# A change to a kernel

A Trainium2 kernel in raw Bass. Each change is traced through the code before it is run; then its result is given, and at the end why.

## The inputs

From the reference program:

~~~python
D_MODEL = 1024
BATCH = 1
SEQ = 512
DEPTH = 1
DEC_BATCH = 8
DEC_SEQ = 4
PAST_LEN = 2048
PAGE_SIZE = 128
HEAD_DIM = 64
POOL_WINDOWS = (2, 4, 8, 16)
POOL_GROUP = D_MODEL // 16
POOL_WIDTH = POOL_GROUP * len(POOL_WINDOWS)
POOL_BUF = max(POOL_WINDOWS) - 1
NSA_HEADS = D_MODEL // 128
NSA_KV_HEADS = 2
NSA_HPG = NSA_HEADS // NSA_KV_HEADS
NSA_WIDTH = NSA_HEADS * HEAD_DIM
KV_WIDTH = 2 * NSA_KV_HEADS * HEAD_DIM
CMP_BLOCK = 32
CMP_STRIDE = 16
SLC_BLOCK = 64
SLC_TOPK = 16
WINDOW = 512
SEL_Q_BLOCK = 32
WIN_Q_BLOCK = 128
MEM_TOKENS = 256
MEM_HEADS = 4
MEM_WIDTH = MEM_HEADS * HEAD_DIM
NUM_BUCKETS = 32
MAX_DISTANCE = 128
N_EXPERTS = 32
TOP_K = 4
D_FF = D_MODEL
SWIGLU_ALPHA = 1.702
SWIGLU_LIMIT = 7.0
MOE_BLOCK = 64
N_BRANCH = 3
EPS = 1e-6
IN_SPLITS = (POOL_WIDTH, NSA_WIDTH, MEM_WIDTH, KV_WIDTH, KV_WIDTH, KV_WIDTH, 3 * NSA_HEADS, N_BRANCH * D_MODEL)
D_IN = sum(IN_SPLITS)
SCALE = HEAD_DIM ** -0.5
kernel_name = "hybrid_pool_nsa_memxattn_moe_step"
~~~

The reference program's inputs, by name, type and shape:

~~~text
x_prompt: float32 [1, 512, 1024]
x_sample: float32 [8, 4, 1024]
cache_cmp_kv: float32 [1, 160, 128, 2, 2, 64]
cache_slc_kv: float32 [1, 160, 128, 2, 2, 64]
cache_win_kv: float32 [1, 8, 512, 2, 2, 64]
cache_mem_kv: float32 [1, 8, 256, 2, 4, 64]
state_pool: float32 [1, 8, 15, 256]
page_table: int32 [8, 16]
mem_prompt: float32 [1, 256, 1024]
rel_bias: float32 [32, 8]
norm1_g: float32 [1, 1024]
w_in: float32 [1, 1024, 4888]
nsa_qk_norm: float32 [1, 4, 64]
mem_qk_norm: float32 [1, 2, 64]
cmp_w: float32 [1, 2, 32, 64, 64]
cmp_pe: float32 [1, 2, 32, 64]
pool_w: float32 [1, 4, 64, 64]
pool_scale: float32 [1, 256]
mem_norm_g: float32 [1, 1024]
w_mem_kv: float32 [1, 1024, 512]
w_up_pool: float32 [1, 256, 1024]
w_up_nsa: float32 [1, 512, 1024]
w_up_mem: float32 [1, 256, 1024]
w_out: float32 [1, 1024, 1024]
norm2_g: float32 [1, 1024]
router_w: float32 [1, 1024, 32]
router_b: float32 [1, 32]
w_gu: float32 [1, 32, 1024, 2048]
b_gu: float32 [1, 32, 2048]
w_down: float32 [1, 32, 1024, 1024]
b_down: float32 [1, 32, 1024]
~~~

## The kernel

This version passes the check below. Parts that the changes do not touch are left out, as marked.

~~~python
import math
from contextlib import ExitStack
import numpy as np
import concourse.bass as bass
from concourse import mybir
F32 = mybir.dt.float32
BF16 = mybir.dt.bfloat16
I32 = mybir.dt.int32
U32 = mybir.dt.uint32
ALU = mybir.AluOpType
ACT = mybir.ActivationFunctionType
AX = mybir.AxisListType.X
# ... lines 13 to 17 left out
NT = 5
ROWS = [128, 128, 128, 128, 32]
KD = D // 128
# ... lines 21 to 36 left out
WTOK = 1560
# ... lines 38 to 55 left out
def shape_constants():
# ... lines 57 to 72 left out
    c["c_before"] = np.triu(np.ones((128, 128), np.float32), 1)
# ... lines 74 to 126 left out
def lay_out(a):
# ... lines 128 to 138 left out
    f["w_tok"] = np.concatenate([q, w[:, qm0:c0], w[:, s0:s0 + 128], w[:, w0:w0 + 128], w[:, c0:s0],
# ... lines 140 to 191 left out
def build_program(nc, i, o, stop_after=99):
    ctx = ExitStack()
    with ctx:
        of_phase = []
        def sem(name):
            of_phase.append(nc.alloc_semaphore(name=name))
            return of_phase[-1]
# ... lines 199 to 207 left out
        psum = ctx.enter_context(nc.psum_tensor("psum", [128, 8, 512], F32))
# ... lines 209 to 222 left out
        def bank(b, n=1):
            return psum[:, b] if n == 1 else psum[:, b:b + n]
        ident = take(128)
        ones = take(128)
# ... lines 227 to 231 left out
        sumsq, root, rinv = take(8), take(8), take(8)
# ... lines 233 to 238 left out
        hT = take(KD, NTOK)
        gates = take(NT, 24)
        oT_at = cursor[0]
        oT_nsa = take(4, NTOK)
        oT_mem = take(2, NTOK)
        oT_pool = take(2, NTOK)
        tail_base = cursor[0]
        qT = take(4, NTOK)
        qmT = take(2, NTOK)
        ksT = take(NTOK)
        kwT = take(NTOK)
        kmT = take(2, MEM)
        v_slc = take(NT, 128)
        v_win = take(NT, 128)
        zm = take(2, 512)
        kcT = take(NS + 1, 128)
        v_cmp = take(NS + 1, 128)
        phase_base = cursor[0]
        mT = take(KD, MEM)
        w_tok = take(KD, WTOK)
        w_mem = take(KD, 512)
        w_u_at = cursor[0]
        w_u = take(KD, 256)
        mem = take(2, D)
        xT = take(2, D)
        zt = arena[:, oT_at:oT_at + 2 * WTOK].rearrange("p (b n) -> p b n", b=2)
        zsq = take(D)
        gain_rows = take(1408)
        ss16, rt16, ri16 = take(16), take(16), take(16)
# ... lines 268 to 274 stand in the diff
        table = [arena[:, a:a + BIASL] for a in at_words]
        scr_desc = scratch("scr_desc", [8, 128 * BIASL])
        cursor[0] = phase_base
        page_row = take(NS * PAGES, dt=U32)
        after_pages = cursor[0]
        u_prompt = take(2, 16 + NP_TOK)
        u_sample = take(2, NS, 16 + TS)
        sum_a = take(2, 16 + NP_TOK)
        sum_b = take(2, 16 + NP_TOK)
        ssum_a = take(2, NS, 16 + TS)
        ssum_b = take(2, NS, 16 + TS)
        dT = take(2, NTOK)
        inv_count = take(2, NP_TOK)
        w_pool = take(2, 128)
        hist = take(256)
        u_rows = take(2, 256)
        u_new = take(2, NS * TS)
        early_base = cursor[0]
        gain_kc = take(128)
        w_cmp = take(2, 8, 128)
        pe_cmp = take(2, 8, 2)
        sub_rows = take(2, ROWF)
        early_end = cursor[0]
        assert early_end <= w_u_at
        s_cw = lasting("s_cw")
        s_pg = sem("s_pg")
        s_ix = sem("s_ix")
        page_list = sub_rows[:, 1, 0:NS * PAGES].bitcast(I32)
        s_sub = [lasting(f"s_sub{n}") for n in range(3)]
        s_subw = [lasting(f"s_subw{n}") for n in range(3)]
        s_const = sem("s_const")
        s_gain = sem("s_gain")
        s_rel, s_rp = sem("s_rel"), sem("s_rp")
# ... lines 308 to 313 stand in the diff
        s_pool = sem("s_pool")
        s_root = sem("s_root")
        s_gc = sem("s_gc")
        s_xT = [sem(f"s_xT{n}") for n in range(7)]
        s_xn = sem("s_xn")
        s_fix = sem("s_fix")
        s_tp = sem("s_tp")
        s_hT = sem("s_hT")
        s_zp = sem("s_zp")
        s_ze = sem("s_ze")
        s_sq = sem("s_sq")
        s_ss = sem("s_ss")
        s_rt = sem("s_rt")
        s_zn = sem("s_zn")
        s_vc = sem("s_vc")
        s_gn = sem("s_gn")
        s_zo = [sem(f"s_zo{n}") for n in range(2)]
        s_mo = sem("s_mo")
        s_tq = sem("s_tq")
        s_te = sem("s_te")
        s_cp = sem("s_cp")
        s_up = sem("s_up")
        s_ue = sem("s_ue")
        s_pl = sem("s_pl")
        s_uz = sem("s_uz")
        s_ht = sem("s_ht")
        s_he = sem("s_he")
        s_uo = sem("s_uo")
        s_dT = sem("s_dT")
# ... lines 343 to 354 left out
        rows_of = lambda n: ROWS[n] if n < NT else 128
        src = lambda n: x[0:rows_of(n), n, :] if n < NT else mem[:, n - NT, :]
        dstT = lambda n: hT[:, :, 128 * n:128 * n + rows_of(n)] if n < NT else mT[:, :, 128 * (n - NT):128 * (n - NT) + 128]
# ... lines 358 to 374 left out
        def bf16_parts(link, pool, parts, rest, part_f32):
            for part in range(3):
                q = slice(32 * part, 32 * part + 32)
# ... lines 378 to 386 left out
        SP_PAGES, ACT_PAGES, POOL_PAGES = range(0, 7), range(7, 10), range(10, PAGES)
        def load_page(eng, dst, table, s, pg, sem):
            at = PAGES * s + pg
            first = eng.value_load(page_row[0:1, at:at + 1], min_val=0, max_val=n_rows - 128)
            eng.dma_start(dst, i[table][bass.ds(first, 128)]).then_inc(sem, 16)
        def gather_page(pool, dst, table, s, pg, sem):
            at = PAGES * s + pg
            pool.indirect_dma_start(dst, None, i[table], bass.IndirectOffsetOnAxis(page_row[:, at:at + 1], 0)).then_inc(sem, 16)
        def load_sub(eng, s, pgs):
            for pg in pgs:
                load_page(eng, page_of(sub_buf(s), pg), "cache_cmp", s, pg, s_sub[s % 3])
        def gather_sub(pool, s):
            for pg in POOL_PAGES:
                gather_page(pool, page_of(sub_buf(s), pg), "cache_cmp", s, pg, s_subw[s % 3])
        with nc.Block() as block:
            @block.sync
            def _(sp):
                def load_x(n):
                    r = rows_of(n)
                    from_ = i["x_all"][128 * n:128 * n + r] if n < NT else i["mem"][128 * (n - NT):128 * (n - NT) + 128]
                    sp.dma_start(src(n), from_).then_inc(s_x[n], 16)
                def load_turned(n):
                    r = rows_of(n)
                    if n >= 2:
                        sp.wait_ge(s_hT, n - 1)
                    sp.dma_start(xT[:, n % 2, 0:KD * r], i["x_turned"][n, :, 0:KD * r]).then_inc(s_xT[n], 16)
                w = i["w_tok"].rearrange("(k p) n -> p k n", p=128)
                def load_w_tok(c):
                    a, b = CH[c]
# ... lines 416 to 422 stand in the diff
                load_x(1)
                load_turned(1)
                load_w_tok(1)
                for part in range(3):
                    sp.dma_start(rel_rest[32 * part:32 * part + 32], i["rel_bias"]).then_inc(s_rel, 16)
                for c in range(2, 4):
                    load_w_tok(c)
                sp.dma_start(gain_rows, i["gain_rows"].partition_broadcast(128).rearrange("p a n -> p (a n)")
                             ).then_inc(s_gain, 16)
                for n in range(2, 7):
                    load_x(n)
                for n in range(2, 4):
                    load_turned(n)
                sp.dma_start(w_mem, i["w_mem"].rearrange("(k p) n -> p k n", p=128)).then_inc(s_wmem, 16)
                sp.dma_start(w_u, i["w_u"].rearrange("(k p) n -> p k n", p=128)).then_inc(s_wmem, 16)
                sp.dma_start(desc_b[0:97].bitcast(I32), i["c_dist_desc"]).then_inc(s_oh, 16)
                sp.dma_start(asc_b[0:97].bitcast(I32), i["c_dist_asc"]).then_inc(s_oh, 16)
                sp.dma_start(out_ws[:, 0:508], i["cache_win"][:, 4:512]).then_inc(s_cp, 16)
                sp.dma_start(out_ps[:, 0:11], i["state_pool"][:, 4:15]).then_inc(s_cp, 16)
                load_turned(4)
                for n in range(NT):
                    r = ROWS[n]
                    z = zt[0:r, n % 2]
                    sp.wait_ge(s_zn, n + 1)
                    sp.wait_ge(s_ze, 4 * n + 4)
                    if n < 4:
                        oc, os_, ow = tok_rows(out_cp, n), tok_rows(out_sp, n), tok_rows(out_wp, n)
                        sp.dma_start(ow[:, 0:128], z[:, 896:1024]).then_inc(s_zo[n % 2], 16)
                        sp.dma_start(ow[:, 128:256], z[:, 1408:1536]).then_inc(s_zo[n % 2], 16)
# ... lines 452 to 462 left out
                sp.dma_start(out_mp.rearrange("(m p) c -> p m c", p=128), zm).then_inc(s_mo, 16)
                sp.wait_ge(s_zp, 22)
                sp.dma_start(page_list, i["page_list"].partition_broadcast(128).rearrange("p a n -> p (a n)")).then_inc(s_pg, 16)
                sp.dma_start(inv_count, i["c_inv_count"].rearrange("p (k t) -> p k t", k=2)).then_inc(s_pl, 16)
                sp.dma_start(w_pool, i["w_pool"].rearrange("k p n -> p k n")).then_inc(s_pl, 16)
                sp.dma_start(hist[0:120], i["state_pool"].rearrange("s t c -> (s t) c")).then_inc(s_pl, 16)
                sp.dma_start(w_cmp, i["w_cmp"].rearrange("p (c j m) -> p c j m", c=2, j=8)).then_inc(s_cw, 16)
                sp.dma_start(pe_cmp, i["pe_cmp"].rearrange("p (c j r) -> p c j r", c=2, j=8)).then_inc(s_cw, 16)
                sp.dma_start(gain_kc, i["gain_rows"][:, 1280:1408].partition_broadcast(128)
                             .rearrange("p a n -> p (a n)")).then_inc(s_cw, 16)
                sp.wait_ge(s_ix, 1)
                load_sub(sp, 0, range(0, 10))
                for h in range(NH):
                    if h in BY_DVE:
                        sp.wait_ge(s_td, BY_DVE.index(h) + 1)
                    else:
                        sp.wait_ge(s_ta, by_act(h))
                    sp.dma_start(scr_desc[h].rearrange("(p m) -> p m", p=128), table[h]).then_inc(s_tw, 16)
                    load_sub(sp, 1, range(h + h // 3, h + 1 + (h + 1) // 3) if h < 7 else range(9, 10))
                sp.wait_ge(s_he, 4)
                sp.dma_start(out_pp, u_rows[0:15, 0]).then_inc(s_uo, 16)
                sp.dma_start(out_ps[:, 11:15], u_rows[0:32, 1]).then_inc(s_uo, 16)
                sp.wait_ge(s_zo[0], 16 * 15)
                sp.wait_ge(s_zo[1], 16 * 10)
                sp.wait_ge(s_mo, 16)
                sp.wait_ge(s_cp, 32)
                sp.wait_ge(s_uo, 32)
                sp.wait_ge(s_tw, 16 * NH)
            @block.scalar
# ... lines 492 to 498 stand in the diff
                    act.activation(root[0:r, n:n + 1], sumsq[0:r, n:n + 1], ACT.Sqrt, bias=eps[0:r],
                                   scale=1.0 / D).then_inc(s_root, 1)
                def evacuate(n):
                    r = ROWS[n]
                    if n >= 2:
                        act.wait_ge(s_zo[n % 2], 80 * (n // 2))
                        act.wait_ge(s_tq, 2 * n - 2)
                        act.wait_ge(s_vc, n - 1)
                    if n == NT - 1:
                        act.wait_ge(s_zp, 4 * n + 3)
                        for j in range(4):
                            ins = act.activation(zt[0:r, n % 2, 384 * j:384 * j + 384], bank(2)[32 * j:32 * j + 32, 0:384], ACT.Copy)
                            if j:
                                ins.then_inc(s_ze, 1)
                    for c, (a, b) in enumerate(CH):
                        if n == NT - 1 and c < 3:
                            continue
                        act.wait_ge(s_zp, 4 * n + c + 1)
                        if n == 0:
                            act.wait_ge(s_xn, 1)
                            act.activation(zt[0:r, 0, a:b], bank(2 + c)[0:r, 0:b - a], ACT.Copy, scale=rinv[0:r, 0:1]).then_inc(s_ze, 1)
                        else:
                            act.activation(zt[0:r, n % 2, a:b], bank(2 + c)[0:r, 0:b - a], ACT.Copy).then_inc(s_ze, 1)
                def evacuate_mem(m):
                    act.wait_ge(s_zp, 21 + m)
                    act.activation(zm[:, m], bank(2 + m), ACT.Copy).then_inc(s_ze, 1)
                def roots(n):
                    r = rows_of(n)
                    act.wait_ge(s_ss, n + 1)
                    act.activation(rt16[0:r], ss16[0:r], ACT.Sqrt, bias=eps[0:r], scale=1.0 / HD).then_inc(s_rt, 1)
                def heads_out(n):
                    r = ROWS[n]
                    t = slice(128 * n, 128 * n + r)
                    act.wait_ge(s_tq, 2 * n + 1)
                    act.activation(qT[:, :, t], bank(6)[:, 0:4 * r].rearrange("p (a b) -> p a b", a=4), ACT.Copy,
                                   scale=QSCALE).then_inc(s_te, 1)
                    act.wait_ge(s_tq, 2 * n + 2)
                    b7 = bank(7)[:, 0:4 * r].rearrange("p (a b) -> p a b", a=4)
                    act.activation(qmT[:, :, t], b7[:, 0:2], ACT.Copy, scale=QSCALE).then_inc(s_te, 1)
                    act.activation(ksT[:, t], b7[:, 2], ACT.Copy).then_inc(s_te, 1)
                    act.activation(kwT[:, t], b7[:, 3], ACT.Copy).then_inc(s_te, 1)
                def keys_out(m):
# ... lines 541 to 548 stand in the diff
                    if n >= 2:
                        heads_out(n - 2)
                for m in range(2):
                    evacuate_mem(m)
                    roots(NT + m)
                    heads_out(NT - 2 + m)
                for m in range(2):
                    keys_out(m)
                def table_out(h):
                    act.wait_ge(s_tb, h + 1)
                    act.activation(table[h], table_psum(h), ACT.Copy).then_inc(s_ta, 1)
                act.wait_ge(s_uz, 1)
                for k in range(2):
                    act.wait_ge(s_up, 2 * k + 1)
                    act.activation(u_prompt[:, k, 16:16 + HALF], bank(2 + 2 * k)[:, 0:HALF], ACT.Copy).then_inc(s_ue, 1)
                    if k == 0:
                        act.wait_ge(s_bc, 1)
                        act.activation(bias_cmp_p.rearrange("p h m -> p m h"),
                                       bank(0)[:, 0:8 * SHIFTS].rearrange("p (m h) -> p m h", h=8), ACT.Copy).then_inc(s_bce, 1)
                    act.wait_ge(s_up, 2 * k + 2)
                    b = bank(3 + 2 * k)
                    act.activation(u_prompt[:, k, 16 + HALF:], b[:, 0:NP_TOK - HALF], ACT.Copy).then_inc(s_ue, 1)
                    act.activation(u_sample[:, k, :, 16:], b[:, NP_TOK - HALF:HALF].rearrange("p (s t) -> p s t", t=TS),
                                   ACT.Copy).then_inc(s_ue, 1)
                    act.activation(u_new[:, k], b[:, NP_TOK - HALF:HALF], ACT.Copy).then_inc(s_ue, 1)
                    for h in (1, 3, 4) if k == 0 else (5, 6, 7):
                        table_out(h)
                for k in range(2):
                    act.wait_ge(s_ht, k + 1)
                    act.activation(u_sample[:, k, :, 1:16], bank(6 + k)[:, 0:120].rearrange("p (s t) -> p s t", t=15),
                                   ACT.Copy).then_inc(s_he, 1)
                act.wait_ge(s_ht, 3)
                act.activation(u_rows[0:15, 0], bank(0)[0:15, 0:256], ACT.Copy).then_inc(s_he, 1)
                act.wait_ge(s_ht, 4)
                act.activation(u_rows[0:32, 1], bank(1)[0:32, 0:256], ACT.Copy).then_inc(s_he, 1)
                for h in range(2):
                    for k in range(2):
                        act.wait_ge(s_pp, 2 * h + k + 1)
                        act.activation(oT_pool[:, k, h * HALF:(h + 1) * HALF], bank(2 + 2 * k + h)[:, 0:HALF], ACT.Copy,
                                       scale=psc[:, k:k + 1]).then_inc(s_po, 1)
            @block.vector
            def _(dve):
                link = linked(dve, s_dve, [0])
                dve.memset(ones, 1.0).then_inc(s_ones, 1)
                dve.memset(eps, EPS).then_inc(s_ones, 1)
                dve.memset(rel_parts[96:97], NEG).then_inc(s_r97, 1)
                def norm(n):
# ... lines 596 to 606 stand in the diff
                    dve.tensor_tensor(dstT(n), xT[:, n % 2].rearrange("p (k t) -> p k t", k=KD),
                                      g1c.unsqueeze(2).to_broadcast([128, KD, 128]), ALU.mult).then_inc(s_hT, 1)
# ... lines 609 to 626 stand in the diff
                    heads = 16 if n < NT else 4
                    z = zt[0:r, n % 2, 0:D] if n < NT else zm[:, n - NT, 0:256]
                    g = gain_rows[0:r, 0:D] if n < NT else gain_rows[0:r, D:D + 256]
                    zh = z.rearrange("p (h d) -> p h d", d=HD)
                    dve.wait_ge(s_sq, n + 1)
                    dve.tensor_reduce(ss16[0:r, 0:heads], zsq[0:r, 0:heads * HD].rearrange("p (h d) -> p h d", d=HD),
                                      AX, ALU.add).then_inc(s_ss, 1)
                    dve.wait_ge(s_rt, n + 1)
                    link(dve.reciprocal(ri16[0:r, 0:heads], rt16[0:r, 0:heads]))
# ... lines 636 to 654 stand in the diff
                dve.wait_ge(s_zp, 22)
                dve.memset(u_prompt[:, :, 0:16], 0.0).then_inc(s_uz, 1)
                dve.wait_ge(s_rp, 12)
                dve.wait_ge(s_r97, 1)
                dve.tensor_copy(rel97[0:97], rel_parts[0:97].unsqueeze(2).to_broadcast([97, 8, 128])).then_inc(s_r97, 1)
                dve.wait_ge(s_pg, 16)
                dve.tensor_scalar(page_row, page_list, float(PAGE), cols[:, 0:1], ALU.mult, ALU.add).then_inc(s_ix, 1)
                for h in BY_DVE:
                    dve.wait_ge(s_tb, h + 1)
                    dve.tensor_copy(table[h], table_psum(h)).then_inc(s_td, 1)
                dve.wait_ge(s_pl, 48)
                dve.wait_ge(s_uz, 1)
                us, sa, sb_ = u_sample, ssum_a, ssum_b
                W = 16 + NP_TOK
                WS = 16 + TS
                for k in range(2):
                    u, a, b = u_prompt[:, k], sum_a[:, k], sum_b[:, k]
                    dve.wait_ge(s_ue, 4 * k + 4)
                    link(dve.tensor_tensor(a[:, 1:W], u[:, 1:W], u[:, 0:W - 1], ALU.add))
                    link(dve.tensor_tensor(b[:, 3:W], a[:, 3:W], a[:, 1:W - 2], ALU.add))
                    if k:
                        link(dve.tensor_tensor(a[:, 7:W], b[:, 7:W], b[:, 3:W - 4], ALU.add))
                        link(dve.tensor_tensor(b[:, 15:W], a[:, 15:W], a[:, 7:W - 8], ALU.add))
                    link(dve.tensor_copy(a[64:128, 16:W], b[64:128, 16:W]))
                    link(dve.tensor_tensor(a[:, 16:W], a[:, 16:W], inv_count[:, k], ALU.mult))
                    dve.tensor_tensor(dT[:, k, 0:NP_TOK], a[:, 16:W], u[:, 16:W], ALU.subtract).then_inc(s_dT, 1)
                dve.wait_ge(s_he, 2)
                for k in range(2):
                    x_, y_, z_ = us[:, k], sa[:, k], sb_[:, k]
# ... lines 684 to 691 left out
                    for h in range(2):
                        q = slice(64 * h, 64 * h + 64)
                        link(dve.tensor_scalar(z_[q, :, 16:WS], y_[q, :, 16:WS], 1.0 / (2, 4, 8, 16)[2 * k + h], None, ALU.mult))
                    dve.tensor_tensor(dT[:, k, NP_TOK:].rearrange("p (s t) -> p s t", t=TS), z_[:, :, 16:WS],
                                      x_[:, :, 16:WS], ALU.subtract).then_inc(s_dT, 1)
            @block.gpsimd
            def _(pool):
                pool.wait_ge(s_rel, 48)
                bf16_parts(linked(pool, s_rp, [0]), pool, rel_parts, rel_rest, rel_part)
                for n in range(NT + 2):
                    r = rows_of(n)
                    if n:
                        pool.wait_ge(s_ss, n)
                    if n == 0:
                        pool.wait_ge(s_root, 7)
                    if n < NT:
                        pool.wait_ge(s_ze, 4 * n + 2)
                        z = zt[0:r, n % 2, 0:D]
                        pool.tensor_tensor(zsq[0:r], z, z, ALU.mult).then_inc(s_sq, 1)
                        pool.wait_ge(s_ze, 4 * n + 3)
                        pool.tensor_copy(v_slc[0:r, n], zt[0:r, n % 2, 1280:1408])
                        pool.tensor_copy(v_win[0:r, n], zt[0:r, n % 2, 1408:1536]).then_inc(s_vc, 1)
                    else:
                        pool.wait_ge(s_ze, 16 + n)
                        z = zm[:, n - NT, 0:256]
                        pool.tensor_tensor(zsq[:, 0:256], z, z, ALU.mult).then_inc(s_sq, 1)
                pool.wait_ge(s_zp, 22)
                pool.wait_ge(s_ix, 1)
                for s in range(2):
                    gather_sub(pool, s)
            @block.tensor
            def _(pe):
# ... lines 724 to 734 stand in the diff
                    if n == NT - 1:
                        pe.wait_ge(s_ze, 4 * n - 3)
                        for k in range(KD):
                            for j in range(4):
# ... lines 739 to 745 stand in the diff
                            mm = pe.matmul(bank(5)[0:r, 0:b - a], dstT(n)[:, k], w_tok[:, k, a:b], start=(k == 0), stop=(k == KD - 1))
                        mm.then_inc(s_zp, 1)
# ... lines 748 to 764 stand in the diff
                        pe.wait_ge(s_ze, 19)
# ... lines 766 to 773 stand in the diff
                        r = ROWS[n]
                        z = zt[0:r, n % 2]
                        if n:
                            pe.wait_ge(s_te, 4 * n - 3)
                        for p in range(4):
                            mm = pe.transpose(bank(6)[:, p * r:(p + 1) * r], z[:, p * 128:p * 128 + 128], ident[0:r, 0:r])
                        mm.then_inc(s_tq, 1)
                        if n:
                            pe.wait_ge(s_te, 4 * n)
                        for p in range(4):
                            mm = pe.transpose(bank(7)[:, p * r:(p + 1) * r], z[:, 512 + p * 128:640 + p * 128],
                                              ident[0:r, 0:r])
                        mm.then_inc(s_tq, 1)
                    else:
                        pe.wait_ge(s_te, 20 + n - NT)
                        for p in range(2):
                            mm = pe.transpose(bank(7)[:, p * 128:(p + 1) * 128], zm[:, n - NT, p * 128:p * 128 + 128], ident)
                        mm.then_inc(s_tq, 1)
                for n in range(1, 7):
                    project(n - 1)
                    if n >= 3:
                        heads(n - 3)
                project(6)
                for n in range(4, 7):
                    heads(n)
                def bias_table(h):
                    if h == 1:
                        pe.wait_ge(s_bce, 1)
                    elif h >= 2 and h - 2 in BY_DVE:
# ... lines 803 to 806 left out
                    pe.matmul(bank(b0), rel97[0:97, h], desc_b[0:97, 0:512], start=True, stop=True)
                    pe.matmul(bank(b1)[:, 0:BIASL - 512], rel97[0:97, h], desc_b[0:97, 512:], start=True, stop=True
# ... lines 809 to 830 left out
                for k in range(2):
                    pe.transpose(bank(6 + k)[:, 0:120], hist[0:120, k * 128:k * 128 + 128], ident[0:120, 0:120]
                                 ).then_inc(s_ht, 1)
                pe.wait_ge(s_ue, 8)
                for k in range(2):
                    mm = pe.transpose(bank(0)[0:15, k * 128:k * 128 + 128], u_prompt[:, k, 16 + NP_TOK - 15:], ident)
                mm.then_inc(s_ht, 1)
                for k in range(2):
                    mm = pe.transpose(bank(1)[0:32, k * 128:k * 128 + 128], u_new[:, k], ident)
# ... lines 840 to 956 left out
        with nc.Block() as block:
# ... lines 958 to 995 left out
            def _(act):
# ... lines 997 to 1002 left out
                for r in range(2):
                    q = slice(64 * r, 64 * r + 64)
# ... lines 1005 to 1021 left out
                def blocks_in(s, c):
# ... lines 1023 to 1027 left out
                    for r in range(2):
                        q = slice(64 * r, 64 * r + 64)
# ... lines 1030 to 1068 left out
            def _(dve):
                link = linked(dve, s_d2, [0])
                dve.tensor_tensor(both_halves, ident[:, 0:64], ident[:, 64:128], ALU.add).then_inc(s_bh, 1)
                dve.wait_ge(s_cw, 48)
                cp = dve.tensor_copy
                def after(s):
# ... lines 1075 to 1082 left out
                    link(dve.tensor_tensor(heads(kn[0:n]), heads(bank(6)[0:n, 0:128]),
                                           kc_ri[0:n].unsqueeze(2).to_broadcast([n, 2, HD]), ALU.mult))
# ... lines 1085 to 1094 left out
            def _(pe):
# ... lines 1096 to 1102 left out
                def tokens(c):
# ... lines 1104 to 1108 left out
                    for q in range(4):
                        if c:
                            pe.wait_ge(s_kv[q], 1)
                        for jj in range(2):
                            for g in range(2):
                                at = 2 * jj + g
                                mm = pe.transpose(bank(q)[:, at * n:(at + 1) * n], rows[:, c, 2 * q + jj, g], ident[0:n, 0:n])
# ... lines 1116 to 1145 left out
                def keys(s):
# ... lines 1147 to 1152 left out
                    pe.transpose(bank(7)[:, 0:n], kn[0:n], ident[0:n, 0:n]).then_inc(s_kt, 1)
# ... lines 1154 to 1181 left out
        C, M, S, W_ = range(4)
# ... lines 1183 to 1211 left out
        with nc.Block() as block:
# ... lines 1213 to 1233 left out
            def _(pool):
                blocks_of = lambda ap: ap.rearrange("p (j k) -> p j k", j=32)
                def mask_blocks(r):
                    pool.wait_ge(d_pk, r + 1)
                    pool.tensor_tensor(blocks_of(scores[:, 0:PAST]), blocks_of(bias_slc),
                                       pick[:, r, 3, 0:32].unsqueeze(2).to_broadcast([128, 32, 64]),
# ... lines 1240 to 1255 left out
            def _(act):
# ... lines 1257 to 1282 left out
                def heads_out(r):
                    filled(act, 6, "o", r)
                    for g in range(2):
                        q = slice(64 * g, 64 * g + 64)
# ... lines 1287 to 1290 left out
                def memory_out(r):
                    b = bank_of("om", r)
                    filled(act, b, "om", r)
                    for mp in range(2):
                        for m2 in range(2):
                            q = slice(64 * m2, 64 * m2 + 64)
# ... lines 1297 to 1317 left out
            def _(dve):
# ... lines 1319 to 1321 left out
                for t in range(TS):
                    q = slice(32 * t, 32 * t + 32)
                    dst = rel_rows[q].rearrange("b (s h t) -> b t s h", s=4, t=TS)[:, t]
                    dve.tensor_copy(dst, rel4[q].unsqueeze(1).to_broadcast([32, 4, 8])).then_inc(s_rr, 1)
                link(dve.memset(q_rows, 0.0))
                link(dve.memset(qm_rows, 0.0))
                for g in range(2):
                    q = slice(64 * g, 64 * g + 64)
# ... lines 1330 to 1332 left out
                for mp in range(2):
                    for m2 in range(2):
                        q = slice(64 * m2, 64 * m2 + 64)
# ... lines 1336 to 1341 left out
                dve.tensor_tensor(bias_new, mask_new, bank(6)[:, 0:32].unsqueeze(1).to_broadcast([128, 2, 32]),
# ... lines 1343 to 1360 left out
                def importance(r):
# ... lines 1362 to 1367 left out
                    dve.tensor_copy(p_exp[0:NCMP_S, r].rearrange("n (s p q) -> n s p q", s=4, p=4),
                                    p_s.unsqueeze(2).to_broadcast([NCMP_S, 4, 4, 8])).then_inc(d_px, 1)
# ... lines 1370 to 1477 left out
            def _(pe):
                rows_of_seq = [slice(32 * s, 32 * s + 32) for s in range(4)]
# ... lines 1480 to 1528 left out
                def turn_compressed(r):
                    pe.wait_ge(d_pn, r + 1)
                    to_fill(pe, 4 + r, "c", r)
                    pe.transpose(bank(4 + r)[0:NCMP_S, 0:128], p_cmp[:, r, 0:NCMP_S], ident).then_inc(full[4 + r], 1)
# ... lines 1533 to 1542 left out
                def turn_memory(r):
# ... lines 1544 to 1546 left out
                    for a in range(2):
                        mm = pe.transpose(bank(6)[:, 128 * a:128 * a + 128], sc_m[:, 128 * a:128 * a + 128], ident)
# ... lines 1549 to 1558 left out
                def turn_selected(r):
                    pe.wait_ge(d_ex, exp_no(S, r))
                    for q in range(4):
                        to_fill(pe, 4 + q, "p", r, q)
                        for a in range(4):
                            at = 128 * (4 * q + a)
                            mm = pe.transpose(bank(4 + q)[:, 128 * a:128 * a + 128], scores[:, at:at + 128], ident)
                        mm.then_inc(full[4 + q], 1)
                    to_fill(pe, 1, "pn", r)
                    pe.transpose(bank(1)[0:32, 0:128], scores[:, PAST:], ident).then_inc(full[1], 1)
# ... lines 1569 to 1582 left out
                def turn_window(r):
                    pe.wait_ge(d_ex, exp_no(W_, r))
                    to_fill(pe, 4, "w", r)
                    for a in range(4):
                        mm = pe.transpose(bank(4)[:, 128 * a:128 * a + 128], sc_w[:, 128 * a:128 * a + 128], ident)
                    mm.then_inc(full[4], 1)
                    to_fill(pe, 0, "wn", r)
                    pe.transpose(bank(0)[0:32, 0:128], new_sc[:, r, 1], ident).then_inc(full[0], 1)
# ... lines 1591 to 1601 left out
                def turn_rows(r):
                    emptied(pe, 2 + r, "sv", r)
                    to_fill(pe, 6, "o", r)
                    pe.transpose(bank(6)[:, 0:128], o_rows[:, r], ident).then_inc(full[6], 1)
                def turn_memory_rows(r):
# ... lines 1607 to 1609 left out
                    for mp in range(2):
                        mm = pe.transpose(bank(b)[:, 128 * mp:128 * mp + 128], om_rows[:, r, 128 * mp:128 * mp + 128], ident)
# ... lines 1612 to 1699 left out
        with nc.Block() as block:
# ... lines 1701 to 1713 left out
            def _(pool):
                for i_q, (n, p) in enumerate(q_steps):
# ... lines 1716 to 1718 left out
                    if kind == MEMB:
                        pool.tensor_tensor(mem_probs(n), mem_probs(n), c[:, 0:4].unsqueeze(2).to_broadcast([128, 4, MEM]),
                                           ALU.mult).then_inc(a_pr, 1)
                    elif kind == CMP:
                        pool.tensor_tensor(compact(n), compact(n), c.rearrange("q (g p) -> q g p", g=2).unsqueeze(3)
                                           .to_broadcast([128, 2, 4, NCMP_P]), ALU.mult).then_inc(a_pr, 1)
# ... lines 1725 to 1777 left out
            def _(dve):
# ... lines 1779 to 1786 left out
                def scores_of(i_q, g):
# ... lines 1788 to 1798 left out
                    elif kind == CMP and g == 0:
# ... lines 1800 to 1810 left out
                        dve.tensor_tensor(sc, sc, best4.unsqueeze(3).to_broadcast([128, 2, 4, NCMP_P]),
# ... lines 1812 to 1851 left out
            def _(pe):
                def queries(i_q):
# ... lines 1854 to 1856 left out
                    tok = slice(128 * t, 128 * t + 128)
# ... lines 1858 to 1862 left out
                    halves = [slice(64 * g, 64 * g + 64) for g in range(2)]
# ... lines 1864 to 1882 left out
                def turn(j):
# ... lines 1884 to 1886 left out
                    for g in range(2):
                        if j:
                            pe.wait_ge((a_ta, a_td)[g], j)
                        for k in range(4):
# ... lines 1891 to 1897 left out
                            mm = pe.transpose(bank(4 + g)[0:rows, 128 * k:128 * k + 128], src, ident)
# ... lines 1899 to 1960 left out
        before = take(128)
# ... lines 1962 to 2038 left out
        with nc.Block() as block:
            @block.sync
            def _(sp):
# ... lines 2042 to 2058 left out
                sp.dma_start(ring[0], weights(slice(0, 1), 0)).then_inc(e_in[0], 16)
                for n in range(NT):
                    if n == NT - 2:
                        sp.wait_ge(x_p, 2 * NT)
                        sp.wait_ge(g_mx, 24)
                        sp.dma_start(ring[1], weights(slice(0, 1), 1)).then_inc(e_in[1], 16)
# ... lines 2065 to 2069 left out
            def _(pool):
# ... lines 2071 to 2078 left out
                link(pool.tensor_tensor(hot_gate.rearrange("p n k e -> p (n k) e"), hot.rearrange("p n k e -> p (n k) e"),
                                        g4.rearrange("p n k -> p (n k)").unsqueeze(2).to_broadcast([128, NT * TOPK, NE]),
# ... lines 2081 to 2106 left out
            def _(dve):
# ... lines 2108 to 2135 left out
                def norm2(n):
                    r = ROWS[n]
                    dve.wait_ge(x_rt, n + 1)
                    link(dve.reciprocal(rinv[0:r, n:n + 1], root[0:r, n:n + 1]))
# ... lines 2140 to 2143 left out
                    dve.scalar_tensor_tensor(x2n[0:r, n % 2], x[0:r, n], rinv[0:r, n:n + 1], g2_row[0:r], ALU.mult, ALU.mult
                                             ).then_inc(x_n, 1)
                def to_hT2(n):
# ... lines 2147 to 2149 left out
                    for h in range(2):
                        dve.wait_ge(x_tp, 2 * n + h + 1)
                        dve.tensor_tensor(hT2[:, n % 2, 4 * h:4 * h + 4, 0:r],
                                          bank(4 + h)[:, 0:4 * r].rearrange("p (a b) -> p a b", a=4),
                                          g2c[:, 4 * h:4 * h + 4].unsqueeze(2).to_broadcast([128, 4, r]), ALU.mult
# ... lines 2155 to 2161 left out
                def logits_in(n):
                    r = ROWS[n]
                    dve.wait_ge(x_lg, n + 1)
                    dve.scalar_tensor_tensor(logit[0:r, n], bank(6)[0:r, 0:NE], rinv[0:r, n:n + 1], router_b[0:r], ALU.mult, ALU.add
# ... lines 2166 to 2193 left out
                dve.tensor_tensor(eg, best[:, :, 0:TOPK], best[:, :, 0:1].to_broadcast([128, NT, TOPK]), ALU.subtract
# ... lines 2195 to 2199 left out
                link(dve.tensor_tensor(flat3(hot), iota32.unsqueeze(1).to_broadcast([128, NT * TOPK, NE]),
                                       flat(best_f).unsqueeze(2).to_broadcast([128, NT * TOPK, NE]), ALU.is_equal))
# ... lines 2202 to 2205 left out
                link(dve.tensor_tensor(g4, eg, eg_sum.unsqueeze(2).to_broadcast([128, NT, TOPK]), ALU.mult))
# ... lines 2207 to 2211 left out
                link(dve.tensor_tensor_scan(ends, ones[:, 0:NE], nblk, 0.0, ALU.mult, ALU.add))
# ... lines 2213 to 2217 left out
                dve.tensor_copy(ebw[0:NBLK + 1], eb[0:NBLK + 1, 0:1].to_broadcast([NBLK + 1, 128])).then_inc(r_eb, 1)
                dve.tensor_copy(n_used[:, 0:1], ends[:, NE - 1:NE])
                dve.wait_ge(r_rank, 1)
                link(dve.tensor_tensor(comb, bank(5)[:, 0:NT * NE].rearrange("p (n e) -> p n e", n=NT),
                                       base_.unsqueeze(1).to_broadcast([128, NT, NE]), ALU.add))
                for n in range(NT):
                    ins = dve.tensor_tensor(hot_any[:, n], hot[:, n], comb[:, n].unsqueeze(1).to_broadcast([128, TOPK, NE]),
# ... lines 2225 to 2237 left out
                for n in range(NT):
# ... lines 2239 to 2241 left out
                    wide = lambda ap, w: ap.unsqueeze(2).to_broadcast([r, TOPK, w])
                    link(dve.tensor_tensor(hot_blk[0:r, s, :, 1], iota128[0:r, 0:NBLK + 1].unsqueeze(1).to_broadcast([r, TOPK, NBLK + 1]),
                                           wide(blk_f[0:r, n], NBLK + 1), ALU.is_equal))
                    dve.tensor_tensor(hot_slot[0:r, s], iota128[0:r, 0:SLOTS].unsqueeze(1).to_broadcast([r, TOPK, SLOTS]),
# ... lines 2246 to 2264 left out
            def _(pe):
                pe.wait_ge(s_hT_again, 16)
                for u in range(24):
# ... lines 2268 to 2271 left out
                    halves = [slice(h * HALF, (h + 1) * HALF) for h in range(2)]
# ... lines 2273 to 2305 left out
                def turn_x(n):
                    r = ROWS[n]
                    for h in range(2):
# ... lines 2309 to 2311 left out
                        for k in range(4):
                            mm = pe.transpose(bank(4 + h)[:, k * r:(k + 1) * r], x[0:r, n, (4 * h + k) * 128:(4 * h + k + 1) * 128],
                                              ident[0:r, 0:r])
# ... lines 2315 to 2350 left out
                pe.matmul(bank(6)[:, 64:65 + NBLK], ebw[0:NBLK + 1], ident[0:NBLK + 1, 0:NBLK + 1], start=True, stop=True
                          ).then_inc(r_ebp, 1)
                pe.wait_ge(r_gm, 3)
                for n in range(NT):
                    r = ROWS[n]
                    out = bank(2)[0:32, 128 * n:128 * n + r] if n < 4 else bank(3)[0:32, 0:r]
                    mm = pe.transpose(out, gmat[0:r, n], ident[0:r, 0:r])
# ... lines 2358 to 2435 left out
        with nc.Block() as block:
            @block.sync
            def _(sp):
                sp.dma_start(ring[2], weights(slice(0, 1), 2)).then_inc(e_in[2], 16)
# ... lines 2440 to 2481 left out
            def _(pool):
                def gather(b):
                    pool.tensor_copy(row_from[:, 0:G].unsqueeze(1), slot_from[:, bass.ds(b, 1)]).then_inc(e_ix, 1)
# ... lines 2485 to 2494 left out
                with pool.Fori(0, NBLK // 9) as nine:
                    with pool.If(9 * nine < blocks):
                        with pool.Fori(0, 9) as one:
                            b = 9 * nine + one
                            with pool.If(b < blocks):
                                pool.wait_ge(e_xT, b + 1)
                                gather(b + 1)
                                pool.tensor_copy(cur_gate[:, 0:G].unsqueeze(1), slot_gate[:, bass.ds(b, 1)]).then_inc(e_ir, 1)
                                pool.tensor_copy(row_to[:, 0:G].unsqueeze(1), slot_row[:, bass.ds(b, 1)]).then_inc(e_ir, 1)
# ... lines 2504 to 2546 left out
            def _(dve):
# ... lines 2548 to 2550 left out
                def to_bias_of(b):
                    dve.tensor_copy(bias_of[0:96], e_match[0:96, bass.ds(b, 1)].to_broadcast([96, 32])).then_inc(e_bs, 1)
# ... lines 2553 to 2601 left out
                for h in range(2):
                    half = slice(512 * h, 512 * h + 512)
                    dve.wait_ge(y_half[h], 16)
                    for k in range(TOPK):
                        ins = dve.tensor_tensor(x_end(ORDER[-1])[:, half], x_end(ORDER[-1])[:, half], four(ORDER[-1])[:, k, half], ALU.add)
# ... lines 2607 to 2697 left out
~~~

## The check

Each version is built for the chip and then run in the instruction-level simulator with its race detector on. The run must end, and the outputs must be finite and agree with the reference within bounds. A version can fail by a data race, a semaphore race, a deadlock, NaN or inf, wrong values, a read of memory that it has not written, or a refusal by the build. The simulator fills memory that was never written with NaN and refuses most reads of bytes that still belong to an earlier tile.

## Change 1, to the kernel above

~~~diff
--- before.py
+++ after.py
@@ -268,7 +268,8 @@
         desc_b = take(BIASL // 2, dt=I32).bitcast(BF16)
         asc_b = take(CMPL // 2, dt=I32).bitcast(BF16)
         rel97 = take(8, 128, dt=BF16)
-        diag = rel97.rearrange("p a b -> p (a b)").bitcast(F32).rearrange("p (s n) -> p s n", s=4)[:, 0:2]
+        diag = rel97.rearrange("p a b -> p (a b)").bitcast(F32).rearrange("p (s n) -> p s n", s=4)
+        root_bank = lambda n: bank(1 if n in (2, 3) else 0)[:, 128 * (n % 4):128 * (n % 4) + rows_of(n)]
         assert cursor[0] <= 53000 - 8 * SHIFTS
         mem_at, zsq_at, gain_at = 44454, 48550, 49574
         at_words = [mem_at + BIASL * h for h in range(6)] + [zsq_at + 256, gain_at]
@@ -308,6 +309,7 @@
         s_ones = sem("s_ones")
         s_x = [sem(f"s_x{n}") for n in range(7)]
         s_wtok = [sem(f"s_wtok{c}") for c in range(4)]
+        s_wt0 = sem("s_wt0")
         s_wmem = sem("s_wmem")
         s_act = sem("s_act")
         s_dve = sem("s_dve")
@@ -416,7 +418,9 @@
                     sp.dma_start(w_tok[:, :, a:b], w[:, :, a:b]).then_inc(s_wtok[c], 16)
                 sp.dma_start(gain_cols, i["gain_cols"]).then_inc(s_gc, 16)
                 load_turned(0)
-                load_w_tok(0)
+                for half in range(2):
+                    q = slice(4 * half, 4 * half + 4)
+                    sp.dma_start(w_tok[:, q, 0:512], w[:, q, 0:512]).then_inc(s_wtok[0] if half else s_wt0, 16)
                 load_x(0)
                 for dst, name in ((ident, "c_ident"), (cols[:, 0:5], "c_cols"), (iota32, "c_iota32")):
                     sp.dma_start(dst, i[name]).then_inc(s_const, 16)
@@ -492,7 +496,7 @@
             def _(act):
                 link = linked(act, s_act, [0])
                 act.wait_ge(s_ones, 2)
-                for n in range(7):
+                def mean_square(n):
                     r = rows_of(n)
                     act.wait_ge(s_x[n], 16)
                     link(act.activation(zsq[0:r], src(n), ACT.Square, accum_out=sumsq[0:r, n:n + 1]))
@@ -541,8 +545,13 @@
                     act.wait_ge(s_tq, 11 + m)
                     act.activation(kmT[:, :, 128 * m:128 * m + 128],
                                    bank(7)[:, 0:256].rearrange("p (a b) -> p a b", a=2), ACT.Copy).then_inc(s_te, 1)
+                for n in range(4):
+                    mean_square(n)
                 for n in range(NT):
                     evacuate(n)
+                    if n == 0:
+                        for m in range(4, 7):
+                            mean_square(m)
                     roots(n)
                     act.wait_ge(s_ze, 4 * n + 4)
                     act.activation(gates[0:ROWS[n], n], zt[0:ROWS[n], n % 2, 1536:WTOK], ACT.Sigmoid).then_inc(s_gn, 1)
@@ -596,11 +605,11 @@
                     r = rows_of(n)
                     dve.wait_ge(s_root, n + 1)
                     link(dve.reciprocal(rinv[0:r, n:n + 1], root[0:r, n:n + 1]))
-                    if n >= 2:
-                        dve.wait_ge(s_tp, n - 1)
+                    if n >= 4:
+                        dve.wait_ge(s_tp, n - 3)
                     if n == 0:
                         dve.wait_ge(s_const, 48)
-                    dve.tensor_scalar(diag[0:r, n % 2, 0:r], ident[0:r, 0:r], rinv[0:r, n:n + 1], None, ALU.mult).then_inc(s_xn, 1)
+                    dve.tensor_scalar(diag[0:r, n % 4, 0:r], ident[0:r, 0:r], rinv[0:r, n:n + 1], None, ALU.mult).then_inc(s_xn, 1)
                 def gained(n):
                     dve.wait_ge(s_xT[n], 16)
                     dve.wait_ge(s_gc, 16)
@@ -609,18 +618,16 @@
                 def rooted(n):
                     dve.wait_ge(s_zp, 4)
                     dve.wait_ge(s_tp, n + 1)
-                    dve.tensor_tensor(dstT(n), dstT(n), bank(n % 2)[:, 0:128].unsqueeze(1).to_broadcast([128, KD, 128]),
+                    dve.tensor_tensor(dstT(n), dstT(n), root_bank(n).unsqueeze(1).to_broadcast([128, KD, 128]),
                                       ALU.mult).then_inc(s_fix, 1)
                 def to_hT(n):
                     r = rows_of(n)
                     g = g1c if n < NT else gmc
                     dve.wait_ge(s_tp, n + 1)
                     dve.wait_ge(s_xT[n], 16)
-                    if n == 2:
-                        dve.wait_ge(s_fix, 1)
                     for k in range(KD):
                         ins = dve.scalar_tensor_tensor(dstT(n)[:, k], xT[:, n % 2, r * k:r * k + r], g[:, k:k + 1],
-                                                       bank(n % 2)[:, 0:r], ALU.mult, ALU.mult)
+                                                       root_bank(n), ALU.mult, ALU.mult)
                     ins.then_inc(s_hT, 1)
                 def head_norm(n):
                     r = rows_of(n)
@@ -636,19 +643,19 @@
                     link(dve.tensor_tensor(zh, zh, ri16[0:r, 0:heads].unsqueeze(2).to_broadcast([r, heads, HD]), ALU.mult))
                     dve.tensor_tensor(z, z, g, ALU.mult).then_inc(s_zn, 1)
                 gained(0)
-                norm(0)
-                norm(1)
+                for n in range(2):
+                    norm(n)
                 to_hT(1)
-                for n in range(2, 7):
-                    if n == 2:
-                        rooted(0)
+                for n in range(2, 4):
                     norm(n)
-                    if n >= 3:
-                        to_hT(n - 1)
+                rooted(0)
+                for n in range(4, 7):
+                    norm(n)
+                for n in range(3, 7):
+                    to_hT(n - 1)
                     if n == 3:
                         dve.wait_ge(s_gain, 16)
-                    if n >= 3:
-                        head_norm(n - 3)
+                    head_norm(n - 3)
                 to_hT(6)
                 for n in range(4, 7):
                     head_norm(n)
@@ -724,11 +731,10 @@
                 def spread_root(n):
                     r = rows_of(n)
                     pe.wait_ge(s_xn, n + 1)
-                    if n >= 2:
-                        pe.wait_ge(s_hT, n - 1)
-                    if n == 2:
+                    if n == 4:
                         pe.wait_ge(s_fix, 1)
-                    pe.matmul(bank(n % 2)[:, 0:r], ones[0:r], diag[0:r, n % 2, 0:r], start=True, stop=True).then_inc(s_tp, 1)
+                        pe.wait_ge(s_hT, 2)
+                    pe.matmul(root_bank(n), ones[0:r], diag[0:r, n % 4, 0:r], start=True, stop=True).then_inc(s_tp, 1)
                 def project(n):
                     r = rows_of(n)
                     pe.wait_ge(s_hT, n + 1)
@@ -739,7 +745,6 @@
                                 mm = pe.matmul(bank(2)[32 * j:32 * j + 32, 0:384], dstT(n)[:, k], w_tok[:, k, 384 * j:384 * j + 384],
                                                start=(k == 0), stop=(k == KD - 1), tile_position=(0, 32 * j))
                         mm.then_inc(s_zp, 3)
-                        spread_root(n + 1)
                         pe.wait_ge(s_ze, 4 * n)
                         a, b = CH[3]
                         for k in range(KD):
@@ -748,17 +753,17 @@
                     elif n < NT:
                         for c, (a, b) in enumerate(CH):
                             if n == 0:
-                                pe.wait_ge(s_wtok[c], 16)
+                                pe.wait_ge(s_wtok[c] if c else s_wt0, 16)
                             if n:
                                 pe.wait_ge(s_ze, 4 * n - 3 + c)
                             for k in range(KD):
+                                if n == c == 0 and k == KD // 2:
+                                    pe.wait_ge(s_wtok[0], 16)
                                 mm = pe.matmul(bank(2 + c)[0:r, 0:b - a], dstT(n)[:, k], w_tok[:, k, a:b],
                                                start=(k == 0), stop=(k == KD - 1))
                             mm.then_inc(s_zp, 1)
-                            if n == c == 0:
-                                spread_root(0)
-                            if c == 0:
-                                spread_root(n + 1)
+                            for m in {(0, 0): (0, 1), (1, 0): (2, 3), (1, 3): (4, 5, 6)}.get((n, c), ()):
+                                spread_root(m)
                     else:
                         if n == NT:
                             pe.wait_ge(s_wmem, 32)
@@ -766,8 +771,6 @@
                         for k in range(KD):
                             mm = pe.matmul(bank(2 + n - NT), dstT(n)[:, k], w_mem[:, k], start=(k == 0), stop=(k == KD - 1))
                         mm.then_inc(s_zp, 1)
-                        if n == NT:
-                            spread_root(n + 1)
                 def heads(n):
                     pe.wait_ge(s_zn, n + 1)
                     if n < NT:
~~~

### Trace

1. Hunks in order.
- `diag` grows from 2 to 4 slots of 128 fp32 over `rel97`. New `root_bank(n)` uses PSUM banks 0 and 1.
- New semaphore `s_wt0`.
- SP: `load_w_tok(0)` becomes two DMAs, k 0:4 on `s_wt0` and k 4:8 on `s_wtok[0]`, columns 0:512.
- ACT: the square and root loop becomes `mean_square(n)` (`zsq`, `sumsq`, `root`, `s_root`).
- ACT: `mean_square` 0..3 runs first, and 4..6 after `evacuate(0)`.
- DVE `norm`: slot `n % 4`, `s_tp` wait `n - 3` for n >= 4.
- DVE `rooted` and `to_hT` read `root_bank(n)`. The `s_fix` wait at n == 2 goes.
- DVE order: norms 0..3, `rooted(0)`, norms 4..6, then `to_hT` and `head_norm`.
- PE `spread_root`: writes `root_bank(n)`, with waits only at n == 4 (`s_fix` 1, `s_hT` 2).
- PE: three `spread_root(n + 1)` calls go. Roots 0,1 follow chunk (0,0), roots 2,3 follow (1,0), roots 4,5,6 follow (1,3). The weight waits are split.

2. `diag` size. `rel97` holds 1024 bf16, which is 512 fp32, or 4 × 128, so the view fits exactly. The later write of `rel97` follows `dve.wait_ge(s_zp, 22)`, raised by matmuls issued after the last `spread_root`. Slots 2 and 3 are written in `norm(2)` and `norm(3)` before PE passes `s_xn` 3 and 4. Slot reuse: `norm(4)` writes slot 0 after `s_tp` 1, `norm(5)` slot 1 after 2, `norm(6)` slot 2 after 3. Each value names the previous reader of that slot.

3. Split weight load. The definition of `CH` is left out; a PSUM bank holds 512 fp32, and `s_ze >= 4n+2` covering `z[0:D]` fits chunks of 512. Chunk (0,0) waits `s_wt0` 16 before k = 0 and `s_wtok[0]` 16 before k = 4. Each DMA has its own semaphore, so neither count can be filled by the other transfer.

4. Map of `root_bank`: n=0 bank 0 columns 0:128; n=1 bank 0 128:256; n=2 bank 1 256:384; n=3 bank 1 384:512; n=4 bank 0 0:32; n=5 bank 0 128:256; n=6 bank 0 256:384. Each matmul has `start=True, stop=True`. The Trainium skill, "PSUM — Partial Sum Buffer", states that such a matmul clears written-bits but leaves data, so neighbouring roots in a bank survive.

5. Can PE write a root bank while DVE reads it? The same page warns that different columns of one bank and quadrant still collide.
- Bank 0 writes 0 and 1 follow chunk (0,0). `to_hT(1)` waits `s_tp` 2, after both. `rooted(0)` waits `s_zp` 4, later still.
- Bank 1 writes 2 and 3 follow chunk (1,0), where `s_zp` is 5. The first reader `to_hT(2)` waits only `s_tp` 3, which does not cover write 3. It comes after `norm(6)` on DVE, and `norm(6)` also waits only `s_tp` 3, which adds nothing. `norm(5)` waits 2 and `norm(4)` waits 1.
- So is write 3 ordered before `to_hT(2)`? `rooted(0)` waits `s_zp` 4, the end of chunk (0,3), before (1,0). `norm(4..6)` wait `s_root` 5..7, which follow `evacuate(0)` on ACT, itself waiting `s_zp` up to 4. No wait on this path reaches `spread_root(3)`.

6. Following step 5 through. PE issues `spread_root(2)` (`s_tp` 3), then `spread_root(3)`, which waits only `pe.wait_ge(s_xn, 4)`. `norm(3)` raised that long before, so the matmul into bank 1 columns 384:512, all 128 partitions, starts right after write 2. DVE passes `dve.wait_ge(s_tp, 3)` and `s_xT[2]` in `to_hT(2)` and reads bank 1 columns 256:384 in eight instructions. `s_xT[2]` comes from `load_turned(2)`, which waits `s_hT` 1 only. No semaphore chain orders the read after write 3. The bytes differ and the bank is the same: an unordered PE write and DVE read on bank 1.

7. Bank 0, second round. `spread_root(4)` waits `s_fix` 1 and `s_hT` 2, covering `rooted(0)` and `to_hT(1)`; writes 5 and 6 follow in matmul order. Reader `to_hT(4)` waits `s_tp` 5 only, but it follows `head_norm(1)` on DVE. That waits `s_sq` 2 (`s_ze` 6) and `s_rt` 2, with `roots(1)` after `evacuate(1)`, which waits `s_zp` 8, raised before writes 4..6. `to_hT(3)` waits `s_tp` 4. `s_xT[4]` waits `s_hT` 3. Nothing printed puts writes 5 and 6 ahead of `to_hT(4)`, so bank 0 has the same unordered pair, later in the run.

8. The moved `mean_square(4..6)` writes `zsq`. Pool's first write of `zsq` waits `s_root` 7, raised after the linked Square of n = 6, so the shared buffer stays ordered. `roots(0)` waits `s_ss` 1, from `head_norm(0)`, which needs `s_sq` 1, from Pool with `s_root` 7 and `s_ze` 2; all are raised earlier on ACT.

9. Deadlock. PE chunk (0,0) needs `s_hT` 1 from `gained(0)`. Roots 0,1 need `norm(0..1)`, fed by `mean_square(0..1)`. `evacuate(0)` needs `s_xn` 1 and `s_zp` 1..4. `project(1)` needs `s_hT` 2 and `s_ze` 1..4. Roots 4..6 need `s_xn` 7; `norm(6)` needs `s_tp` 3 from (1,0) and `s_root` 7, both available. SP issues `load_x(2..6)` before it blocks on `s_hT`. `to_hT(5)` needs `s_xT[5]`, whose load is in lines left out. The printed waits form no cycle.

10. The dropped `s_fix` wait in `to_hT(2)`. `rooted(0)` writes `hT` columns 0:128 and reads bank 0. `to_hT(2)` writes columns 256:384 and reads bank 1, so the two share no bytes. Later PE readers of `hT` tile 0 come after `spread_root(4)`, which waits `s_fix` 1.

11. Weighing. Byte-level dependencies, slot reuse and semaphore counts all close. The findings in steps 6 and 7 are unordered accesses to disjoint columns of one bank by PE and DVE. In time the overlap is unlikely: each write is one short matmul, and for bank 0 DVE sits behind `head_norm(0)` and `head_norm(1)`. In ordering terms no wait closes either pair, and the Trainium skill does not say whether the simulator judges bank conflicts by ordering or by timing. The check counts a PSUM bank conflict as a data race. The first fault met is `spread_root(3)` writing bank 1 against `to_hT(2)` reading it, so the forecast is a data race, with a pass as the alternative if only overlapping bytes or overlapping times are flagged.

Verdict before the run: it fails with a data race (chance of passing: 42 in 100).

### Result

The version failed with a data race.

~~~text
PsumBankConflict: PSUM bank conflict (core 0): DVE READ(psum) and the earlier PE WRITE(psum) both use PSUM bank 1, partitions 0-31, and nothing orders them: the earlier instruction is PE instruction #44 and engine DVE is only synchronized with PE instructions through #43.
Prior Instruction I-1012 :  PE Matmult wait:S[s_xn]>=4 out=[dt.float32@psum_set+896:[[4096, 128], [1, 128]]] in=[dt.float32@arena_set+52246:[[53000, 128], [1, 128]], dt.float32@arena_set+128:[[53000, 128], [1, 128]]] start_tensor_calc=True stop_tensor_calc=True tile_size=(128, 128) tile_position=(0, 0)  update:S[s_tp]++1
Current Instruction I-685 : DVE TensorScalarPtr wait:S[s_xT2]>=16 out=[dt.float32@arena_set+5742:[[53000, 128], [1, 128]]] in=[dt.float32@arena_set+46502:[[53000, 128], [1, 128]], dt.float32@arena_set+5376:[[53000, 128], [1, 1]], dt.float32@psum_set+768:[[4096, 128], [1, 128]]] op0=AluOpType.mult reverse0=False op1=AluOpType.mult reverse1=False apply_transpose=False is_tensor_scalar_addr=False is_scalar_tensor_tensor=True is_tensor_tensor_scan=False negate_second_output=False 
~~~

## Trying a fix

Step 6 found this. PE I-1012, waiting `s_xn` 4, is `spread_root(3)` at psum 896; DVE I-685, waiting `s_xT2`, is `to_hT(2)` reading 768, synchronized only through #43. `to_hT` must await its whole root group, which also mends step 7's bank 0 pair.

~~~diff
--- before.py
+++ after.py
@@ -624,5 +624,5 @@
                     r = rows_of(n)
                     g = g1c if n < NT else gmc
-                    dve.wait_ge(s_tp, n + 1)
+                    dve.wait_ge(s_tp, 2 if n < 2 else 4 if n < 4 else 7)
                     dve.wait_ge(s_xT[n], 16)
                     for k in range(KD):
~~~

Counts 2, 4 and 7 cover every root written in the group before `to_hT` reads its bank. No cycle arises: roots 2 and 3 need only `s_xn` 4, and roots 4 to 6 need `s_xn` 7, `s_fix` 1 and `s_hT` 2, all raised earlier on DVE. `rooted(0)` is already covered by `s_zp` 4. The remaining risk is a second fault in the moved squares or in left-out lines. Chance of passing: 88 in 100.

The patched version passed the check.

The pass confirms that waits of 2, 4 and 7 order each `to_hT` read after its group's writes; no run tested the `n >= 4` part alone, and a chip was not tried. The patch cures the fault. It gives up only DVE's chance to read a root while later roots of its group are still being written. `rooted(0)` needs no mending, since its `s_zp` 4 follows both writes of its group.

## Why change 1 failed

The rule is that accesses of two engines to one bank and the same 32-partition quadrant need an ordering, even for disjoint columns. The message states it, and the Trainium skill, "PSUM — Partial Sum Buffer", agrees that such columns collide. Before the change, tiles alternated `bank(n % 2)` and `spread_root` waited `s_hT` n - 1 for n >= 2, plus `s_fix` at n == 2.

By that page a chip raises `PSUM_COLLISION` and may read wrong data if the two overlap in time; no run here shows whether they would.

The trace in hindsight. Steps 5 and 6 decided it, and they hold. Step 1 is loose in two places: its DVE order leaves out `to_hT(1)`, which stands between `norm(1)` and `norm(2)`, and its "waits only at n == 4" leaves out the `s_xn` wait that `spread_root` has at every n. The result settles step 11's doubt: the simulator judges bank conflicts by ordering, and disjoint columns count. The message says nothing of step 7's bank 0 pair; the patched version closes it with the wait of 7. Step 3 inferred `CH`, whose definition is left out, from the bank size and the `s_ze` waits, and step 9 left the load behind `s_xT[5]` unseen; neither bore on the fault.

To carry over. When a change packs several matmul outputs into columns of one PSUM bank, check that each DVE or ACT access is ordered against every PE write to that bank and quadrant, not only the write of its own columns. Either side may wait: the reader for the write, as in the patch, or the write for the reader, as `spread_root(4)` does.
